# Start-up of the decoder step: the prompt and sample loads split and reordered around the first weight units, with the matching waits and first-pass statistics on the Scalar and Vector engines

A Trainium2 kernel in raw Bass, reviewed for correctness before it was run.

## The reference

~~~python
import math
import jax, jax.numpy as jnp
from jax import lax
import numpy as np
D_MODEL = 1024
BATCH = 1
SEQ = 512
DEPTH = 2
DEC_BATCH = 8
DEC_SEQ = 8
PAST_LEN = 4096
PAGE_SIZE = 128
N_MEM = 256
D_CONV = D_MODEL
CONV_W = 3
D_SG = D_MODEL
SG_GROUPS = 8
SG_GROUP_DIM = D_SG // SG_GROUPS
CHUNK = 128
X_HEADS = 4
X_HEAD_DIM = D_MODEL // X_HEADS
N_KEYS = 128
N_EXPERTS = N_KEYS * N_KEYS
PEER_HEADS = 8
PEER_TOPK = 16
PEER_QDIM = 256
PEER_HALF = PEER_QDIM // 2
PEER_BLOCK = 128
EPS = 1e-6
N_IN = 3 * D_CONV + 2 * D_SG + 2 * D_MODEL
SPLITS = (D_CONV, 2 * D_CONV, 3 * D_CONV, 3 * D_CONV + D_SG, 3 * D_CONV + 2 * D_SG,
          3 * D_CONV + 2 * D_SG + D_MODEL)
kernel_name = 'hybrid_conv_sgu_peer_decoder_step'
def _rmsnorm(x, g):
    xf = x.astype(jnp.float32)
    y = xf * lax.rsqrt(jnp.mean(xf * xf, axis=-1, keepdims=True) + EPS)
    return (y * g).astype(x.dtype)
def _layernorm(x, g, b):
    xf = x.astype(jnp.float32)
    mu = jnp.mean(xf, axis=-1, keepdims=True)
    var = jnp.mean(jnp.square(xf - mu), axis=-1, keepdims=True)
    return ((xf - mu) * lax.rsqrt(var + EPS) * g + b).astype(x.dtype)
def _spatial_gate(vn, sg_w, sg_b):
    bn, L, _ = vn.shape
    c = min(CHUNK, L)
    n = L // c
    vr = vn.reshape(bn, n, c, SG_GROUPS, SG_GROUP_DIM)
    mask = jnp.tril(jnp.ones((c, c), dtype=bool))
    w = jnp.where(mask, sg_w[:, :c, :c], 0).astype(vn.dtype)
    mixed = jnp.einsum('gts,bnsgd->bntgd', w, vr) + sg_b[:, :c].T[:, :, None].astype(vn.dtype)
    return mixed.reshape(bn, L, D_SG)
def _mixer(h, conv_buf, p):
    proj = jnp.einsum('bld,dn->bln', h, p['w_in'])
    b_g, c_g, h_a, u, v, g_a, g_b = jnp.split(proj, SPLITS, axis=-1)
    z = c_g * h_a
    L = z.shape[1]
    zp = jnp.concatenate([conv_buf.astype(z.dtype), z], axis=1)
    conv = sum(p['conv_w'][j] * zp[:, j:j + L] for j in range(CONV_W))
    new_buf = zp[:, L:]
    o_a = jnp.einsum('blc,cd->bld', b_g * conv, p['w_a_out'])
    u = jax.nn.gelu(u)
    vn = _layernorm(jax.nn.gelu(v), p['sg_ln_g'], p['sg_ln_b'])
    s = _spatial_gate(vn, p['sg_w'], p['sg_b'])
    o_b = jnp.einsum('blc,cd->bld', u * s, p['w_b_out'])
    m = jax.nn.sigmoid(g_a) * o_a + jax.nn.sigmoid(g_b) * o_b
    return jnp.einsum('bld,de->ble', m, p['w_mix_o']), new_buf, vn
def _mem_kv(mem, g_mem, w_k, w_v):
    m = _rmsnorm(mem, g_mem)
    bn = mem.shape[0]
    k = jnp.einsum('bmd,de->bme', m, w_k).reshape(bn, N_MEM, X_HEADS, X_HEAD_DIM)
    v = jnp.einsum('bmd,de->bme', m, w_v).reshape(bn, N_MEM, X_HEADS, X_HEAD_DIM)
    return k, v
def _cross_attn(h, mem_k, mem_v, w_q, w_o):
    bn, L, _ = h.shape
    q = jnp.einsum('bld,de->ble', h, w_q).reshape(bn, L, X_HEADS, X_HEAD_DIM)
    s = jnp.einsum('blhe,bmhe->bhlm', q, mem_k.astype(q.dtype)).astype(jnp.float32) / math.sqrt(X_HEAD_DIM)
    pr = jax.nn.softmax(s, axis=-1).astype(h.dtype)
    o = jnp.einsum('bhlm,bmhe->blhe', pr, mem_v.astype(h.dtype)).reshape(bn, L, D_MODEL)
    return jnp.einsum('bld,de->ble', o, w_o)
def _peer(h, w_pq, sub_keys, peer_u, peer_v):
    bn, L, D = h.shape
    t = h.reshape(-1, D)
    T = t.shape[0]
    q = jnp.einsum('td,de->te', t, w_pq).reshape(T, PEER_HEADS, 2, PEER_HALF)
    s = jnp.einsum('thpk,hpnk->thpn', q, sub_keys.astype(q.dtype)).astype(jnp.float32)
    s1, i1 = lax.top_k(s[:, :, 0], PEER_TOPK)
    s2, i2 = lax.top_k(s[:, :, 1], PEER_TOPK)
    cand = (s1[..., :, None] + s2[..., None, :]).reshape(T, PEER_HEADS, PEER_TOPK * PEER_TOPK)
    cidx = (i1[..., :, None] * N_KEYS + i2[..., None, :]).reshape(T, PEER_HEADS, PEER_TOPK * PEER_TOPK)
    top_s, pos = lax.top_k(cand, PEER_TOPK)
    idx = jnp.take_along_axis(cidx, pos, axis=-1).reshape(T, PEER_HEADS * PEER_TOPK)
    g = jax.nn.softmax(top_s, axis=-1).reshape(T, PEER_HEADS * PEER_TOPK).astype(t.dtype)
    pad = (-T) % PEER_BLOCK
    tp = jnp.pad(t, ((0, pad), (0, 0))).reshape(-1, PEER_BLOCK, D)
    ip = jnp.pad(idx, ((0, pad), (0, 0))).reshape(-1, PEER_BLOCK, PEER_HEADS * PEER_TOPK)
    gp = jnp.pad(g, ((0, pad), (0, 0))).reshape(-1, PEER_BLOCK, PEER_HEADS * PEER_TOPK)
    def block(args):
        tb, ib, gb = args
        ue = jnp.take(peer_u, ib, axis=0).astype(tb.dtype)
        a = jax.nn.gelu(jnp.einsum('td,ted->te', tb, ue))
        ve = jnp.take(peer_v, ib, axis=0).astype(tb.dtype)
        return jnp.einsum('te,ted->td', gb * a, ve)
    out = lax.map(block, (tp, ip, gp)).reshape(-1, D)[:T]
    return out.reshape(bn, L, D)
def _layer(x, conv_buf, mem_k, mem_v, p):
    mo, new_buf, vn = _mixer(_rmsnorm(x, p['g_mix']), conv_buf, p)
    x = x + mo
    x = x + _cross_attn(_rmsnorm(x, p['g_xattn']), mem_k, mem_v, p['w_xq'], p['w_xo'])
    x = x + _peer(_rmsnorm(x, p['g_ffn']), p['w_pq'], p['sub_keys'], p['peer_u'], p['peer_v'])
    return x, new_buf, vn
def setup_inputs(seed: int = 0) -> dict:
    key = jax.random.key(seed)
    ks = jax.random.split(key, 32)
    f32 = jnp.float32
    def nrm(k, shape, scale):
        return jax.random.normal(k, shape, f32) * scale
    def gain(k, shape):
        return 1.0 + 0.01 * jax.random.normal(k, shape, f32)
    return {
        'x_prompt': nrm(ks[0], (BATCH, SEQ, D_MODEL), 1.0),
        'x_sample': nrm(ks[1], (DEC_BATCH, DEC_SEQ, D_MODEL), 1.0),
        'state_conv': nrm(ks[2], (DEPTH, DEC_BATCH, CONV_W - 1, D_CONV), 0.5),
        'cache_mem_k': nrm(ks[3], (DEPTH, DEC_BATCH, N_MEM, X_HEADS, X_HEAD_DIM), 1.0),
        'cache_mem_v': nrm(ks[4], (DEPTH, DEC_BATCH, N_MEM, X_HEADS, X_HEAD_DIM), 1.0),
        'mem_prompt': nrm(ks[5], (BATCH, N_MEM, D_MODEL), 1.0),
        'g_mix': gain(ks[6], (DEPTH, D_MODEL)),
        'w_in': nrm(ks[7], (DEPTH, D_MODEL, N_IN), D_MODEL ** -0.5),
        'conv_w': nrm(ks[8], (DEPTH, CONV_W, D_CONV), CONV_W ** -0.5),
        'w_a_out': nrm(ks[9], (DEPTH, D_CONV, D_MODEL), D_CONV ** -0.5),
        'sg_ln_g': gain(ks[10], (DEPTH, D_SG)),
        'sg_ln_b': nrm(ks[11], (DEPTH, D_SG), 0.01),
        'sg_w': nrm(ks[12], (DEPTH, SG_GROUPS, CHUNK, CHUNK), CHUNK ** -0.5),
        'sg_b': 1.0 + nrm(ks[13], (DEPTH, SG_GROUPS, CHUNK), 0.01),
        'w_b_out': nrm(ks[14], (DEPTH, D_SG, D_MODEL), D_SG ** -0.5),
        'w_mix_o': nrm(ks[15], (DEPTH, D_MODEL, D_MODEL), D_MODEL ** -0.5),
        'g_xattn': gain(ks[16], (DEPTH, D_MODEL)),
        'g_mem': gain(ks[17], (DEPTH, D_MODEL)),
        'w_xq': nrm(ks[18], (DEPTH, D_MODEL, D_MODEL), D_MODEL ** -0.5),
        'w_xk': nrm(ks[19], (DEPTH, D_MODEL, D_MODEL), D_MODEL ** -0.5),
        'w_xv': nrm(ks[20], (DEPTH, D_MODEL, D_MODEL), D_MODEL ** -0.5),
        'w_xo': nrm(ks[21], (DEPTH, D_MODEL, D_MODEL), D_MODEL ** -0.5),
        'g_ffn': gain(ks[22], (DEPTH, D_MODEL)),
        'w_pq': nrm(ks[23], (DEPTH, D_MODEL, PEER_HEADS * PEER_QDIM), D_MODEL ** -0.5),
        'sub_keys': nrm(ks[24], (DEPTH, PEER_HEADS, 2, N_KEYS, PEER_HALF), PEER_HALF ** -0.5),
        'peer_u': nrm(ks[25], (DEPTH, N_EXPERTS, D_MODEL), D_MODEL ** -0.5),
        'peer_v': nrm(ks[26], (DEPTH, N_EXPERTS, D_MODEL), PEER_HEADS ** -0.5),
        'g_final': gain(ks[27], (D_MODEL,)),
    }
def reference(x_prompt, x_sample, state_conv, cache_mem_k, cache_mem_v, mem_prompt,
              g_mix, w_in, conv_w, w_a_out, sg_ln_g, sg_ln_b, sg_w, sg_b, w_b_out, w_mix_o,
              g_xattn, g_mem, w_xq, w_xk, w_xv, w_xo,
              g_ffn, w_pq, sub_keys, peer_u, peer_v, g_final):
    xp, xs = x_prompt, x_sample
    conv_p, mk_p, mv_p, conv_s, sgv_s = [], [], [], [], []
    for l in range(DEPTH):
        p = dict(g_mix=g_mix[l], w_in=w_in[l], conv_w=conv_w[l], w_a_out=w_a_out[l],
                 sg_ln_g=sg_ln_g[l], sg_ln_b=sg_ln_b[l], sg_w=sg_w[l], sg_b=sg_b[l],
                 w_b_out=w_b_out[l], w_mix_o=w_mix_o[l], g_xattn=g_xattn[l],
                 w_xq=w_xq[l], w_xo=w_xo[l], g_ffn=g_ffn[l], w_pq=w_pq[l],
                 sub_keys=sub_keys[l], peer_u=peer_u[l], peer_v=peer_v[l])
        mk, mv = _mem_kv(mem_prompt, g_mem[l], w_xk[l], w_xv[l])
        zero_buf = jnp.zeros((xp.shape[0], CONV_W - 1, D_CONV), xp.dtype)
        xp, nb_p, _ = _layer(xp, zero_buf, mk, mv, p)
        conv_p.append(nb_p)
        mk_p.append(mk)
        mv_p.append(mv)
        xs, nb_s, vn_s = _layer(xs, state_conv[l], cache_mem_k[l], cache_mem_v[l], p)
        conv_s.append(nb_s)
        sgv_s.append(vn_s)
    y_prompt = _rmsnorm(xp, g_final)
    y_sample = _rmsnorm(xs, g_final)
    new_state_conv_p = jnp.stack(conv_p)
    new_mem_k_p = jnp.stack(mk_p)
    new_mem_v_p = jnp.stack(mv_p)
    new_state_conv_s = jnp.stack(conv_s)
    new_sg_v_s = jnp.stack(sgv_s)
    return (y_prompt, y_sample, new_state_conv_p, new_mem_k_p, new_mem_v_p, new_state_conv_s, new_sg_v_s)
_drawn_inputs = setup_inputs
def setup_inputs(seed=0):
    import zlib
    import numpy as np
    out = dict(_drawn_inputs(seed))
    spreads = {}
    factors = {'sg_ln_g': 3.119,
     'sg_ln_b': 4.023,
     'sg_b': 2.93,
     'g_xattn': 3.632,
     'g_mem': 4.733,
     'g_final': 38.063,
     'g_ffn': 3.34}
    for name, (base, spread) in spreads.items():
        noise = np.random.default_rng([zlib.crc32(name.encode()), seed]).standard_normal(out[name].shape)
        drawn = base * np.exp(spread * noise) if base else spread * noise
        out[name] = __import__('jax').numpy.asarray(drawn.astype(out[name].dtype))
    for name, factor in factors.items():
        out[name] = (out[name] * factor).astype(out[name].dtype)
    return out
~~~

## The kernel before

This version passed the check below.

Parts that the change does not touch are left out, as marked.

~~~python
from contextlib import ExitStack
import concourse.bass as bass
from concourse import mybir
P = 128
DM = 1024
KC = DM // P
SEQ, NSEQ, NDEC = 512, 8, 8
NS = NSEQ * NDEC
GROUPS = [[(0, P), (1, P)], [(2, P), (3, P), (4, NS)]]
GC = 2 * P
NTILE = 5
DEPTH, CW = 2, 3
HEADS, HD, NMEM = 4, 256, 256
MC = NMEM // P
PH, NK, TOPK = 8, 128, 16
NE = NK * NK
NSEL = PH * TOPK
EPS = 1e-6
UW = 512
SLOTS = 3
BLK = 4
UF = KC * UW
GRP = 4
NU, NV = 4, 4
WRING = 4
NDIAG = 6
TSLOT = 4
LAG = 8
FIRST = 38
HEAD = 40
WIDE = 64
CLOSE = 56
OVER = 3
STEPS = 17
GATE_STEP = 15
SEGS = 8
DIAG_EARLY = 3
LOWEST = -3.0e38
# ... lines 39 to 41 left out
ALU = mybir.AluOpType
ACT = mybir.ActivationFunctionType
AX = mybir.AxisListType.X
# ... lines 45 to 149 left out
def plan_jobs():
# ... lines 151 to 155 left out
    for p in range(2 * DEPTH):
# ... lines 157 to 159 left out
        for k, (name, owner, width, cost) in enumerate(mine):
# ... lines 161 to 163 left out
            if name[1] == "ss":
                at = 6
            elif name[1] == "os" and name[2]:
                at = bank[p, "os", 0]
            else:
# ... lines 169 to 252 left out
def decoder_step(nc, A, O):
# ... lines 254 to 266 left out
    UNIT = {u: i for i, u in enumerate(units)}
    owner = dict(jobs)
    with ExitStack() as ctx:
        def sb(name, shape, dt=F32):
            return ctx.enter_context(nc.sbuf_tensor(name, shape, dt))
        def sem(name):
            s = ctx.enter_context(nc.semaphore(name))
# ... lines 274 to 276 left out
        X = sb("X", [P, NTILE, DM])
        NM = GC + NS
        RH = sb("RH", [P, KC * NM])
        RB = sb("RB", [P, 7 * DM])
        RV = sb("RV", [P, 3 * DM])
        W = sb("W", [P, SLOTS * UF])
        T = sb("T", [P, TSLOT, DM])
        urow = sb("urow", [P, NU, DM])
        vrow = sb("vrow", [P, NV, DM])
        KV = sb("KV", [P, 4 * DM])
        TMP = sb("TMP", [P, 1684])
# ... lines 288 to 292 left out
        iota_i = sb("iota_i", [P, TOPK], I32)
        eps = sb("eps", [P, 1])
        zcarry = sb("zcarry", [P, KC, CW - 1])
        PAR = sb("PAR", [6 * KC, P])
        PARC = sb("PARC", [P, 6 * KC])
        stT = sb("stT", [P, KC, 2 * NSEQ])
        zl = sb("zl", [P, KC, 2 + 2 * NSEQ])
        ssq = sb("ssq", [P, 8])
        std = sb("std", [P, 8])
        rstd = sb("rstd", [P, 8])
        bns = sb("bns", [P, NTILE, 2, 6])
# ... lines 304 to 318 left out
        SGB = sb("SGB", [KC, P])
# ... lines 320 to 325 left out
        ps = ctx.enter_context(nc.psum_tensor("ps", [P, 8, 512], F32))
        F = KC * NM
# ... lines 328 to 338 left out
        S = [RB[:, 0:2 * DM], KV[:, 0:2 * DM], RB[:, 2 * DM:4 * DM]]
        XN = RV[:, :].rearrange("p (t d) -> p t d", t=3)
        VT = XN
        mT = RV[:, 0:F].rearrange("p (c n) -> p c n", c=KC)
        PT = RV[:, 0:8 * GC].rearrange("p (i n) -> p i n", i=8)
# ... lines 344 to 352 left out
        NZ = CW - 1 + GC
# ... lines 354 to 387 left out
        pool_chain = sem("pool_chain")
        x_in = sem("x_in")
        const_done = sem("const_done")
        par_in = sem("par_in")
# ... lines 392 to 433 left out
            def __init__(self, eng, s):
                self.eng, self.s, self.n = eng, s, 0
            def mark(self, ins):
                self.n += 1
                ins.then_inc(self.s, 1)
            def wait(self):
                self.eng.wait_ge(self.s, self.n)
            def link(self, ins):
                self.mark(ins)
                self.wait()
        def await_job(eng, name):
            eng.wait_ge(job_done, JOB[name] + 1)
        def await_evac(eng, name):
            eng.wait_ge(act_evac if owner[name] == "act" else dve_evac, TURN[name])
        def tiles_to(p, i):
            return sum(len(GROUPS[q % 2]) for q in range(p)) + i + 1
        def norms_to(p, n, i):
            return 3 * tiles_to(p, -1) + n * len(GROUPS[p % 2]) + i + 1
        def layer_of(p):
            return p // 2
        def owned(engine):
            return [n for n, o in jobs if o == engine]
        LAST_SC = [(p, "sc", PH - 1) for p in range(2 * DEPTH)]
        def final_place(t):
            return XN[:, t, :] if t < 3 else RB[:, (t - 3) * DM:(t - 2) * DM] if t < 4 else RB[0:NS, DM:2 * DM]
        def topk_steps(p, i, step):
            first, after = topk_window(p, i)
            return first + round((after - first) * min(step, STEPS) / STEPS)
        def head_window(p, h):
            first = AHEAD[p, "sc", h]
            after = AHEAD[p, "sc", h + 1] if h + 1 < PH else FIRST if p == 0 else step_base(p) - OVER
            return first, after
        def turns_to(p, i, h=PH - 1):
            n = sum(PH + len(GROUPS[q % 2]) - 1 for q in range(p))
            return n + h + 1 if i == 0 else n + PH + i
        def sum_step(m):
            p = pass_of_pick(m)
            return step_base(p) + m - pick_base(p) + LAG
        def turn_of_pick(m):
            q, e = picks[m]
            return turns_to(peer_tiles[q][0], peer_tiles[q][1], e // TOPK)
        def await_sum(eng, m):
            if m in on_pe:
                eng.wait_ge(v_on_pe, pe_turn[m] + 1)
            else:
                eng.wait_ge(v_on_dve, dve_turn[m] + 1)
        block = ctx.enter_context(nc.Block())
        @block.sync
        def _(sp):
            def load_x():
                sp.dma_start(X[:, 0:4, :], A["x_prompt"][0].rearrange("(t p) d -> p t d", p=P)).then_inc(x_in, 16)
                sp.dma_start(X[0:NS, 4, :], A["x_sample"].rearrange("b l d -> (b l) d")).then_inc(x_in, 16)
            def load_vectors(p):
                l = layer_of(p)
                for i, g in enumerate(("g_mix", "g_xattn", "g_mem")):
                    sp.dma_start(PAR[i * KC:(i + 1) * KC, :], A[g][l].rearrange("(c p) -> c p", p=P)).then_inc(par_in, 16)
                sp.dma_start(PAR[3 * KC:6 * KC, :], A["conv_w"][l].rearrange("j (c p) -> (j c) p", p=P)).then_inc(par_in, 16)
                sp.dma_start(sgw, A["sg_w"][l].rearrange("g t s -> t g s")).then_inc(gat_in, 16)
                if p % 2:
                    sp.dma_start(state, A["state_conv"][l].rearrange("b j d -> (b j) d")).then_inc(st_in, 16)
                    for b in range(NSEQ):
                        sp.dma_start(sgw8[b * NDEC:(b + 1) * NDEC, :, :],
                                     A["sg_w"][l, :, 0:NDEC, 0:NDEC].rearrange("g t s -> t g s")).then_inc(sg8_in, 16)
                sp.dma_start(ln_g, A["sg_ln_g"][l].partition_broadcast(P)).then_inc(ln_in, 16)
                sp.dma_start(ln_b, A["sg_ln_b"][l].partition_broadcast(P)).then_inc(ln_in, 16)
                sp.dma_start(SGB[:, :], A["sg_b"][l]).then_inc(sgb_in, 16)
            def store_values(p):
                l = layer_of(p)
                sp.wait_ge(vn_done, tiles_to(p, 2))
                sp.dma_start(O["new_sg_v_s"][l].rearrange("b l d -> (b l) d"), VT[0:NS, 2, :]).then_inc(vn_out, 16)
                await_evac(sp, (p, "zo"))
                sp.dma_start(O["new_state_conv_p"][l].rearrange("b j d -> (b j) d"), zlo[0:2, :]).then_inc(zlo_out, 16)
                sp.dma_start(O["new_state_conv_s"][l].rearrange("b j d -> (b j) d"),
                             zlo[2:2 + 2 * NSEQ, :]).then_inc(zlo_out, 16)
            def load_memory(p):
                l = layer_of(p)
                await_evac(sp, (p, "ob", KC - 1))
                if p % 2:
                    for m in range(MC):
                        sp.dma_start(ktok[:, m, :], O["new_mem_k_p"][l, 0, m * P:(m + 1) * P].rearrange("p h e -> p (h e)")).then_inc(kv_in, 16)
                        sp.dma_start(vmem[:, m, :], O["new_mem_v_p"][l, 0, m * P:(m + 1) * P].rearrange("p h e -> p (h e)")).then_inc(kv_in, 16)
                else:
                    sp.dma_start(mem, A["mem_prompt"][0].rearrange("(m p) d -> p m d", p=P)).then_inc(mem_in, 16)
                sp.dma_start(ffn_g, A["g_ffn"][l].partition_broadcast(P)).then_inc(ffn_in, 16)
            def store_memory(p, kind, src, name, s):
                l = layer_of(p)
                for m in range(MC):
                    await_evac(sp, (p, kind, m))
                    sp.dma_start(O[name][l, 0, m * P:(m + 1) * P].rearrange("p h e -> p (h e)"), src[:, m, :]).then_inc(s, 16)
                sp.wait_ge(s, 32 * (l + 1))
            def load_subkeys(p):
                sp.dma_start(skeys, A["sub_keys"][layer_of(p)].rearrange("h i n k -> n (h i) k")).then_inc(skeys_in, 16)
            asides = []
            for p in range(2 * DEPTH):
                if p:
                    asides.append((LAST_SC[p - 1], load_vectors, (p,)))
                if p % 2:
                    asides.append(((p, "zo"), store_values, (p,)))
                asides.append(((p, "ob", KC - 1), load_memory, (p,)))
                if not p % 2:
                    asides.append(((p, "k", MC - 1), store_memory, (p, "k", ktok, "new_mem_k_p", k_out)))
                    asides.append(((p, "vv", MC - 1), store_memory, (p, "vv", vmem, "new_mem_v_p", v_out)))
                asides.append(((p, "ss") if p % 2 else (p, "s", 1), load_subkeys, (p,)))
            cols = {"c": ("w_in", 1), "h": ("w_in", 2), "b": ("w_in", 0), "u": ("w_in", 3), "v": ("w_in", 4),
                    "ga": ("w_in", 5), "gb": ("w_in", 6), "oa": ("w_a_out", 0), "ob": ("w_b_out", 0),
                    "mo": ("w_mix_o", 0), "k": ("w_xk", 0), "vv": ("w_xv", 0), "q": ("w_xq", 0),
                    "xo": ("w_xo", 0), "pq": ("w_pq", 0)}
            load_x()
            load_vectors(0)
            for i, (p, kind, n) in enumerate(units):
                if i >= SLOTS:
                    while asides and JOB[asides[0][0]] < unit_last[i - SLOTS]:
                        job, aside, args = asides.pop(0)
                        await_job(sp, job)
                        aside(*args)
                    sp.wait_ge(job_done, unit_last[i - SLOTS] + 1)
                if kind in ("kb", "vb"):
                    src = A["cache_mem_k" if kind == "kb" else "cache_mem_v"][layer_of(p), 2 * n:2 * n + 2]
                    src, dst = src.rearrange("b (m p) h e -> p (b m) (h e)", p=P), row_slot((p, kind, n))
                elif kind in ("v", "mo", "k", "vv", "xo"):
                    name, part = cols[kind]
                    src = A[name][layer_of(p), n * 4 * P:(n + 1) * 4 * P, part * DM:(part + 1) * DM].rearrange("(k p) n -> p k n", p=P)
                    dst = row_slot((p, kind, n))
                else:
                    name, part = cols[kind]
                    c0 = part * DM + n * UW
                    src = A[name][layer_of(p), :, c0:c0 + UW].rearrange("(k p) n -> p k n", p=P)
                    dst = slot((p, kind, n))
                sp.dma_start(dst, src).then_inc(unit_in[i % SLOTS], 16)
            assert not asides
            await_job(sp, LAST_SC[-1])
            sp.wait_ge(idx_done, turns_to(2 * DEPTH - 1, 0))
            sp.dma_start(ffn_g, A["g_final"].partition_broadcast(P)).then_inc(ffn_in, 16)
            for t in range(NTILE):
                sp.wait_ge(y_done, t + 1)
                dst = O["y_prompt"][0, t * P:(t + 1) * P, :] if t < 4 else O["y_sample"].rearrange("b l d -> (b l) d")
                src = final_place(t)
                sp.dma_start(dst, src).then_inc(y_out, 16)
            for s, n in ((vn_out, DEPTH), (zlo_out, 2 * DEPTH), (k_out, 2 * DEPTH), (v_out, 2 * DEPTH), (y_out, NTILE)):
                sp.wait_ge(s, 16 * n)
        @block.gpsimd
        def _(pool):
            ch = Chain(pool, pool_chain)
            ch.mark(pool.memset(ident[:, :], 0.0))
            ch.mark(pool.memset(tri[:, :], 1.0))
            ch.mark(pool.memset(tri64[:, :], 1.0))
            ch.mark(pool.memset(own[:, :], 0.0))
            ch.mark(pool.iota(iota_i[:, :], pattern=[[1, TOPK]], base=0, channel_multiplier=0))
            ch.wait()
            ch.mark(pool.affine_select(out=ident[:, :], in_=ident[:, :], compare_op=ALU.not_equal, fill=1.0,
                                       base=0, pattern=[[-1, P]], channel_multiplier=1))
            ch.mark(pool.affine_select(out=tri[:, :], in_=tri[:, :], compare_op=ALU.is_ge, fill=0.0,
                                       base=0, pattern=[[1, P]], channel_multiplier=-1))
            ch.mark(pool.tensor_copy(iota16[:, :], iota_i[:, :]))
            ch.mark(pool.memset(own[:, NS - NDEC:NS], 1.0))
            t64 = tri64[:, :].rearrange("p (b t) -> p b t", b=NSEQ)
            ch.link(pool.affine_select(out=t64, in_=t64, compare_op=ALU.is_ge, fill=0.0,
                                       base=0, pattern=[[8, 8], [1, 8]], channel_multiplier=-1))
            pool.affine_select(out=t64, in_=t64, compare_op=ALU.is_ge, fill=0.0,
                               base=0, pattern=[[-8, 8], [0, 8]], channel_multiplier=1).then_inc(const_done, 1)
# ... lines 594 to 614 left out
        def _(pe):
# ... lines 616 to 690 left out
            def trunk(p):
                l, g = layer_of(p), p % 2
                tiles = GROUPS[g]
                nt = len(tiles)
# ... lines 695 to 846 left out
        def _(act):
# ... lines 848 to 875 left out
                        act.wait_ge(w_done, groups[0])
                    if peer_tiles[q][1] == 0:
                        act.wait_ge(gate_done, PH * peer_tiles[q][0] + e // TOPK + 1)
                    ch.link(act.activation(gel[:, :], dots[:, at, :], ACT.Gelu_apprx_tanh))
                    for j in range(GRP):
                        w = act.activation(wts[:, at, j:j + 1], gel[:, j:j + 1], ACT.Copy,
                                           scale=gate[:, q % TSLOT, e + j:e + j + 1])
                    w.then_inc(w_done, 1)
                    groups[0] += 1
                diagonals_to(until)
            def diagonals_to(n):
                while diagonals[0] < len(on_pe_picks) and sum_step(on_pe_picks[diagonals[0]]) - DIAG_EARLY < n:
                    m = on_pe_picks[diagonals[0]]
                    act.wait_ge(w_done, m // GRP + 1)
                    if pe_turn[m] >= NDIAG:
                        act.wait_ge(v_on_pe, pe_turn[m] - NDIAG + 1)
                    act.activation(diag[:, pe_turn[m] % NDIAG, :], ident[:, :], ACT.Copy,
                                   scale=wts[:, m // GRP % WRING, m % GRP:m % GRP + 1]).then_inc(diag_done, 1)
                    diagonals[0] += 1
            def finished(name):
                peer_to(AHEAD[name])
                await_job(act, name)
            def emptied(name):
                peer_to(AHEAD[name])
                await_evac(act, name)
            def take(name):
                assert mine[len(seen)] == name, (mine[len(seen)], name)
                seen.append(name)
                finished(name)
            def evac(name, out, in_, func=ACT.Copy):
                take(name)
                act.activation(out, in_, func).then_inc(act_evac, 1)
            def trunk(p):
                l, g = layer_of(p), p % 2
                tiles = GROUPS[g]
                nt = len(tiles)
                def squares(n):
                    for i, (t, rows) in enumerate(tiles):
                        if n == 0 and l:
                            act.wait_ge(x_final, tiles_to(p - 2, i))
                        if n == 1:
                            finished((p, "mo", nt - 1))
                        if n == 2:
                            finished((p, "o", KC - 1))
                        if n:
                            emptied((p, "mo" if n == 1 else "xo", i))
                        ch.mark(act.activation(XN[0:rows, i, :], X[0:rows, t, :], ACT.Square, accum_out=ssq[0:rows, i:i + 1]))
                    ch.wait()
                    act.activation(std[:, 0:nt], ssq[:, 0:nt], ACT.Sqrt, bias=eps[:, :], scale=1.0 / DM).then_inc(sq_done, 1)
                evac((p, "par"), PARC[:, :], ps[:, BANK[p, "par"], 0:6 * KC])
                if g:
                    evac((p, "st"), stT[:, :, :], chunks(ps[:, BANK[p, "st"], 0:KC * 2 * NSEQ]))
                squares(0)
                for i, (t, rows) in enumerate(tiles):
                    take((p, "v", i))
                    finished((p, "n", 0, nt - 1))
                    act.activation(VT[0:rows, i, :], pt((p, "v", i), rows), ACT.Gelu_apprx_tanh).then_inc(act_evac, 1)
                act.wait_ge(ln_stat, tiles_to(p, nt - 1))
                act.activation(std[:, 0:nt], bna[:, 0:nt, 1], ACT.Sqrt, bias=eps[:, :]).then_inc(ln_std, 1)
                n = ncols(g)
                if p:
                    act.wait_ge(idx_done, turns_to(p - 1, len(GROUPS[(p - 1) % 2]) - 1 if g == 0 else 0))
                for a in range(2):
                    for c in range(BLK * a, BLK * a + BLK):
                        evac((p, "c", c), F1[:, c, 0:n], pf((p, "c", c)))
                    for c in range(BLK * a, BLK * a + BLK):
                        evac((p, "u", c), F2[:, c, 0:n], pf((p, "u", c)), ACT.Gelu_apprx_tanh)
                if g:
                    emptied((p, "h", KC - 1))
                    evac((p, "zo"), zlo, pt((p, "zo"), 2 + 2 * NSEQ))
                    act.wait_ge(zlo_out, 32 * (l + 1))
                    act.wait_ge(vn_out, 16 * (l + 1))
                emptied((p, "b", KC - 1))
                for a in range(2):
                    for c in range(BLK * a, BLK * a + BLK):
                        evac((p, "ga", c), mT[:, c, 0:n], pf((p, "ga", c)), ACT.Sigmoid)
                    for c in range(BLK * a, BLK * a + BLK):
                        if a:
                            emptied((p, "ob", c - BLK))
                        evac((p, "gb", c), cs[c % BLK][:, 0:n], pf((p, "gb", c)), ACT.Sigmoid)
                if not g:
                    emptied((p, "ob", KC - 1))
                    act.wait_ge(mem_in, 16 * (l + 1))
                    for m in range(MC):
                        ch.mark(act.activation(RB[:, (2 + m) * DM:(3 + m) * DM], mem[:, m, :], ACT.Square,
                                               accum_out=ssq[:, 5 + m:6 + m]))
                    ch.wait()
                    act.activation(std[:, 5:7], ssq[:, 5:7], ACT.Sqrt, bias=eps[:, :], scale=1.0 / DM).then_inc(mem_std, 1)
                squares(1)
                if not g:
                    for m in range(MC):
                        evac((p, "k", m), ktok[:, m, :], pt((p, "k", m)))
                    for m in range(MC):
                        evac((p, "vv", m), vmem[:, m, :], pt((p, "vv", m)))
                for c in range(KC):
                    evac((p, "q", c), qT[:, c, 0:n], pf((p, "q", c)))
                def exps(i, rows, name):
                    take(name)
                    act.wait_ge(max_done, tiles_to(p, i))
                    if i >= 2:
                        finished((p, "pt", i - 2))
                    for h in range(HEADS):
                        e = act.activation(probs[i % 2][0:rows, h * NMEM:(h + 1) * NMEM],
                                           pt(name, rows)[:, h * NMEM:(h + 1) * NMEM], ACT.Exp,
                                           bias=nmax[0:rows, i, h:h + 1], scale=1.0 / 16.0,
                                           accum_out=rsum[0:rows, i, h:h + 1])
                    e.then_inc(act_evac, 1)
                def evac_probs(i):
                    evac((p, "pt", i), PT[:, :, i * P:(i + 1) * P], chunks(pt((p, "pt", i))))
                def evac_keys(b):
                    evac((p, "kb", b, 0), kbT[b % 2][:, :, 0:P], chunks(pt((p, "kb", b, 0))))
                exps(0, P, (p, "s", 0))
                exps(1, P, (p, "s", 1))
                evac_probs(0)
                if g:
                    evac_keys(0)
                evac_probs(1)
                if g:
                    for b in range(1, NSEQ):
                        evac_keys(b)
                    exps(2, NS, (p, "ss"))
                if not g:
                    act.wait_ge(k_out, 32 * (l + 1))
                for c in range(KC):
                    evac((p, "o", c), oT[:, c, 0:GC], ps[:, BANK[p, "o", c], 0:GC])
                if g:
                    evac((p, "os", NSEQ - 1), probs[0][0:NS, :], pt((p, "os", 0), NS))
                squares(2)
                for h in range(PH):
                    for c in queries_before(h):
                        evac((p, "pq", c), qp[c // 2 % 4][:, c % 2, 0:n], pf((p, "pq", c)))
                    name = (p, "sc", h)
                    take(name)
                    finished((p, "sk", 1))
                    for i, (t, rows) in enumerate(tiles):
                        e = act.activation(S[i][0:rows, h * 256:(h + 1) * 256],
                                           ps[0:rows, BANK[name] + i // 2, i % 2 * 256:i % 2 * 256 + 256], ACT.Copy)
                    e.then_inc(act_evac, 1)
                    if h:
                        head_exp(p, h - 1)
                peer_to(head_window(p, PH - 1)[1] - 1)
                head_exp(p, PH - 1)
            for p in range(2 * DEPTH):
                if not p:
                    act.wait_ge(const_done, 2)
                    act.wait_ge(x_in, 32)
                trunk(p)
            assert len(seen) == len(mine)
            peer_to(step_base(2 * DEPTH))
            act.wait_ge(x_final, len(peer_tiles))
            for t in range(NTILE):
                rows = NS if t == 4 else P
                ch.mark(act.activation(final_place(t), X[0:rows, t, :], ACT.Square, accum_out=ssq[0:rows, t:t + 1]))
            ch.wait()
            act.activation(std[:, 0:NTILE], ssq[:, 0:NTILE], ACT.Sqrt, bias=eps[:, :], scale=1.0 / DM).then_inc(sq_done, 1)
        @block.vector
        def _(dve):
            ch = Chain(dve, dve_chain)
            mine, seen, steps = owned("dve"), [], [0]
            def finish(q):
                t, rows = peer_tiles[q][2:]
                if rows < P:
                    half = T[0:rows, q % TSLOT, :]
                    ch.link(dve.tensor_copy(half, X[rows:P, t, :]))
                    ch.mark(dve.memset(X[rows:P, t, :], 0.0))
                    ch.link(dve.tensor_tensor(X[0:rows, t, :], X[0:rows, t, :], half, ALU.add))
                dve.sem_inc(x_final, 1)
            def merge(k):
                first, after, bank, step = spans[k]
                q = picks[after - 1][0]
                t = peer_tiles[q][2]
                dve.wait_ge(v_on_pe, max(pe_turn[m] for m in on_pe if on_pe[m] == k) + 1)
                before = [dve_turn[m] for m in dve_turn if sum_step(m) < step]
                if before:
                    dve.wait_ge(v_on_dve, before[-1] + 1)
                dve.tensor_tensor(X[:, t, :], X[:, t, :], ps[:, bank:bank + 2, :].rearrange("p a n -> p (a n)"),
                                  ALU.add).then_inc(merged, 1)
                dve.wait_ge(merged, k + 1)
                if after - 1 in tile_last:
                    finish(q)
            def dot(m):
                q, e = picks[m]
                n = m // GRP
                if m % GRP == 0 and n >= WRING:
                    dve.wait_ge(w_done, n - WRING + 1)
                dve.wait_ge(u_in[m % NU], 16 * (m // NU + 1))
                dve.tensor_tensor_reduce(urow[:, m % NU, :], urow[:, m % NU, :], T[:, q % TSLOT, :], 1.0, 0.0,
                                         ALU.mult, ALU.add, dots[:, n % WRING, m % GRP:m % GRP + 1]).then_inc(u_read, 1)
            def sum_up(m):
                q, e = picks[m]
                t = peer_tiles[q][2]
                dve.wait_ge(w_done, m // GRP + 1)
                dve.wait_ge(v_in[m % NV], 16 * (m // NV + 1))
                if dve_turn[m]:
                    dve.wait_ge(v_on_dve, dve_turn[m])
# ... lines 1071 to 1112 left out
            def top_k(p, i):
# ... lines 1114 to 1158 left out
                ch.link(dve.scalar_tensor_tensor(out=sel[r, 0, :], in0=sel[r, 0, :], scalar=float(NK), in1=sel[r, 1, :],
                                                 op0=ALU.mult, op1=ALU.add))
                ins = dve.tensor_scalar(idx[r, kept, :], sel[r, 0, :], float(NE * layer_of(p)), None, ALU.add)
                half = NSEL * rows // P
                if rows < P:
# ... lines 1164 to 1178 left out
            def top_head(p, h):
# ... lines 1180 to 1224 left out
                ch.link(dve.scalar_tensor_tensor(out=sel[:, 0, where], in0=sel[:, 0, where], scalar=float(NK), in1=sel[:, 1, where],
                                                 op0=ALU.mult, op1=ALU.add))
                dve.tensor_scalar(idx[:, kept, where], sel[:, 0, where], float(NE * layer_of(p)), None, ALU.add).then_inc(idx_done, 1)
                breathe()
                if h:
                    weigh_head(p, h - 1)
                breathe()
            def trunk(p):
                l, g = layer_of(p), p % 2
                tiles = GROUPS[g]
                nt = len(tiles)
# ... lines 1236 to 1238 left out
                def norm(k):
                    dve.wait_ge(sq_done, 3 * p + k + 1)
                    ch.link(dve.reciprocal(rstd[:, 0:nt], std[:, 0:nt]))
                    if k == 2:
                        dve.wait_ge(ffn_in, 16 * (p + 1))
# ... lines 1244 to 1279 left out
                dve.wait_ge(ln_std, p + 1)
                ch.link(dve.reciprocal(rstd[:, 0:nt], std[:, 0:nt]))
                dve.wait_ge(ln_in, 32 * (p + 1))
                for i, (t, rows) in enumerate(tiles):
# ... lines 1284 to 1356 left out
                if not g:
                    dve.wait_ge(mem_std, l + 1)
                    ch.link(dve.reciprocal(rstd[:, 5:7], std[:, 5:7]))
                    for m in range(MC):
                        ins = dve.tensor_scalar(mem[:, m, :], mem[:, m, :], rstd[:, 5 + m:6 + m], None, ALU.mult)
# ... lines 1362 to 1373 left out
                    ch.link(dve.tensor_reduce(rmax[0:rows, i, :], pt(name, rows).rearrange("p (h m) -> p h m", h=HEADS), AX, ALU.max))
                    dve.tensor_scalar(nmax[0:rows, i, :], rmax[0:rows, i, :], -1.0 / 16.0, None, ALU.mult).then_inc(max_done, 1)
                def only(b):
                    return own[:, NS - (b + 1) * NDEC:2 * NS - (b + 1) * NDEC].unsqueeze(1).to_broadcast([P, KC, NS])
                def normalise(i, rows, name):
                    emptied(name)
                    ch.link(dve.reciprocal(rinv[0:rows, i, :], rsum[0:rows, i, :]))
                    pr = probs[i % 2][0:rows, :].rearrange("p (h m) -> p h m", h=HEADS)
                    dve.tensor_tensor(pr, pr, rinv[0:rows, i, :].unsqueeze(2).to_broadcast([rows, HEADS, NMEM]), ALU.mult).then_inc(prob_done, 1)
                maxima(0, P, (p, "s", 0))
                maxima(1, P, (p, "s", 1))
                if g:
                    emptied((p, "q", KC - 1))
                    for b in range(NSEQ):
                        dve.tensor_tensor(qS[b], qT[:, :, GC:GC + NS], only(b), ALU.mult).then_inc(qs_done, 1)
                normalise(0, P, (p, "s", 0))
                normalise(1, P, (p, "s", 1))
                if g:
                    for b in range(NSEQ):
                        take((p, "kb", b, 1))
                        done(dve.tensor_copy(kbT[b % 2][:, :, P:2 * P], chunks(pt((p, "kb", b, 1)))))
                    maxima(2, NS, (p, "ss"))
                    normalise(2, NS, (p, "ss"))
                    take((p, "pt", 2))
                    for b in range(NSEQ):
                        ins = dve.tensor_tensor(pS[b], chunks(pt((p, "pt", 2)))[:, :, 0:NS], only(b), ALU.mult)
                        ins.then_inc(ps_done, 1)
                    dve.wait_ge(ps_done, NSEQ * (l + 1))
                    dve.sem_inc(dve_evac, 1)
                    take((p, "ot"))
                    done(dve.tensor_copy(oT[:, :, GC:NM], chunks(ps[:, BANK[p, "ot"], :])))
                add_to_x("xo")
                for i in range(2):
                    take((p, "sk", i))
                    if not g:
                        dve.wait_ge(v_out, 32 * (l + 1))
                    done(dve.tensor_copy(skT[:, 8 * i:8 * i + 8, :], chunks(pt((p, "sk", i)))))
                norm(2)
                for h in range(PH):
                    top_head(p, h)
                weigh_head(p, PH - 1)
            ch.mark(dve.memset(eps[:, :], EPS))
            ch.mark(dve.memset(ssq[:, :], 1.0))
            ch.mark(dve.memset(std[:, :], 1.0))
            ch.mark(dve.memset(bna[:, :, :], 1.0))
            ch.mark(dve.memset(X[NS:P, 4, :], 0.0))
            ch.wait()
            dve.wait_ge(const_done, 1)
            dve.sem_inc(const_done, 1)
            dve.wait_ge(x_in, 32)
            for p in range(2 * DEPTH):
                trunk(p)
            assert len(seen) == len(mine)
            peer_to(step_base(2 * DEPTH))
            dve.wait_ge(sq_done, 3 * 2 * DEPTH + 1)
            ch.link(dve.reciprocal(rstd[:, 0:NTILE], std[:, 0:NTILE]))
            dve.wait_ge(ffn_in, 16 * (2 * DEPTH + 1))
            for t in range(NTILE):
                rows = NS if t == 4 else P
                dve.scalar_tensor_tensor(out=final_place(t), in0=X[0:rows, t, :], scalar=rstd[0:rows, t:t + 1],
                                         in1=ffn_g[0:rows, :], op0=ALU.mult, op1=ALU.mult).then_inc(y_done, 1)
_INS = ["x_prompt", "x_sample", "state_conv", "cache_mem_k", "cache_mem_v", "mem_prompt", "g_mix", "w_in", "conv_w",
        "w_a_out", "sg_ln_g", "sg_ln_b", "sg_w", "sg_b", "w_b_out", "w_mix_o", "g_xattn", "g_mem", "w_xq", "w_xk",
        "w_xv", "w_xo", "g_ffn", "w_pq", "sub_keys", "peer_u", "peer_v", "g_final"]
_OUTS = [("y_prompt", (1, SEQ, DM)), ("y_sample", (NSEQ, NDEC, DM)),
         ("new_state_conv_p", (DEPTH, 1, CW - 1, DM)), ("new_mem_k_p", (DEPTH, 1, NMEM, HEADS, HD)),
         ("new_mem_v_p", (DEPTH, 1, NMEM, HEADS, HD)), ("new_state_conv_s", (DEPTH, NSEQ, CW - 1, DM)),
         ("new_sg_v_s", (DEPTH, NSEQ, NDEC, DM))]
def kernel(**inputs):
    import numpy as _np
    import concourse.bacc as _bacc
    from concourse import mybir as _mybir
    from concourse.bass_utils import run_bass_kernel_spmd as _run
    nc = _bacc.Bacc("TRN2", target_bir_lowering=False, num_devices=1)
    arrays, ins, outs = {}, {}, {}
    for name in _INS:
        a = _np.ascontiguousarray(inputs[name])
        arrays[f"in_{name}_dram"] = a
        ins[name] = nc.dram_tensor(f"in_{name}_dram", a.shape, _mybir.dt.from_np(a.dtype), kind="ExternalInput").ap()
    for name, shape in _OUTS:
        outs[name] = nc.dram_tensor(f"out_{name}_dram", shape, F32, kind="ExternalOutput").ap()
    decoder_step(nc, ins, outs)
    r = _run(nc, [arrays], core_ids=[0])
    return tuple(r.results[0][f"out_{name}_dram"] for name, _ in _OUTS)
~~~

## The change

The change shortens the time before the first pass starts computing. Pass 0 needs only prompt tiles 0 and 1, so these are loaded first. The remaining prompt tiles, the sample tile and the late vectors are queued behind the first two weight units. The Scalar engine runs a small Sqrt early to bring in its table, and in pass 0 it computes the squares before it evacuates the transposed parameters. Both compute engines wait for the rest of X only when pass 1 begins.

~~~diff
--- before.py
+++ after.py
@@ -479,17 +479,24 @@
                 eng.wait_ge(v_on_dve, dve_turn[m] + 1)
         block = ctx.enter_context(nc.Block())
         @block.sync
         def _(sp):
-            def load_x():
-                sp.dma_start(X[:, 0:4, :], A["x_prompt"][0].rearrange("(t p) d -> p t d", p=P)).then_inc(x_in, 16)
+            def load_x(t):
+                x = A["x_prompt"][0, t * P:(t + 2) * P, :].rearrange("(t p) d -> p t d", p=P)
+                sp.dma_start(X[:, t:t + 2, :], x).then_inc(x_in, 16)
+            def load_sample():
                 sp.dma_start(X[0:NS, 4, :], A["x_sample"].rearrange("b l d -> (b l) d")).then_inc(x_in, 16)
             def load_vectors(p):
+                load_early(p)
+                load_late(p)
+            def load_early(p):
                 l = layer_of(p)
                 for i, g in enumerate(("g_mix", "g_xattn", "g_mem")):
                     sp.dma_start(PAR[i * KC:(i + 1) * KC, :], A[g][l].rearrange("(c p) -> c p", p=P)).then_inc(par_in, 16)
                 sp.dma_start(PAR[3 * KC:6 * KC, :], A["conv_w"][l].rearrange("j (c p) -> (j c) p", p=P)).then_inc(par_in, 16)
                 sp.dma_start(sgw, A["sg_w"][l].rearrange("g t s -> t g s")).then_inc(gat_in, 16)
+            def load_late(p):
+                l = layer_of(p)
                 if p % 2:
                     sp.dma_start(state, A["state_conv"][l].rearrange("b j d -> (b j) d")).then_inc(st_in, 16)
                     for b in range(NSEQ):
                         sp.dma_start(sgw8[b * NDEC:(b + 1) * NDEC, :, :],
@@ -537,11 +544,15 @@
             cols = {"c": ("w_in", 1), "h": ("w_in", 2), "b": ("w_in", 0), "u": ("w_in", 3), "v": ("w_in", 4),
                     "ga": ("w_in", 5), "gb": ("w_in", 6), "oa": ("w_a_out", 0), "ob": ("w_b_out", 0),
                     "mo": ("w_mix_o", 0), "k": ("w_xk", 0), "vv": ("w_xv", 0), "q": ("w_xq", 0),
                     "xo": ("w_xo", 0), "pq": ("w_pq", 0)}
-            load_x()
-            load_vectors(0)
+            load_x(0)
+            load_early(0)
             for i, (p, kind, n) in enumerate(units):
+                if i == 2:
+                    load_late(0)
+                    load_x(2)
+                    load_sample()
                 if i >= SLOTS:
                     while asides and JOB[asides[0][0]] < unit_last[i - SLOTS]:
                         job, aside, args = asides.pop(0)
                         await_job(sp, job)
@@ -921,12 +932,17 @@
                             emptied((p, "mo" if n == 1 else "xo", i))
                         ch.mark(act.activation(XN[0:rows, i, :], X[0:rows, t, :], ACT.Square, accum_out=ssq[0:rows, i:i + 1]))
                     ch.wait()
                     act.activation(std[:, 0:nt], ssq[:, 0:nt], ACT.Sqrt, bias=eps[:, :], scale=1.0 / DM).then_inc(sq_done, 1)
+                if p == 0:
+                    squares(0)
+                elif p == 1:
+                    act.wait_ge(x_in, 48)
                 evac((p, "par"), PARC[:, :], ps[:, BANK[p, "par"], 0:6 * KC])
                 if g:
                     evac((p, "st"), stT[:, :, :], chunks(ps[:, BANK[p, "st"], 0:KC * 2 * NSEQ]))
-                squares(0)
+                if p:
+                    squares(0)
                 for i, (t, rows) in enumerate(tiles):
                     take((p, "v", i))
                     finished((p, "n", 0, nt - 1))
                     act.activation(VT[0:rows, i, :], pt((p, "v", i), rows), ACT.Gelu_apprx_tanh).then_inc(act_evac, 1)
@@ -1017,9 +1033,10 @@
                 head_exp(p, PH - 1)
             for p in range(2 * DEPTH):
                 if not p:
                     act.wait_ge(const_done, 2)
-                    act.wait_ge(x_in, 32)
+                    act.activation(std[:, 7:8], eps[:, :], ACT.Sqrt)
+                    act.wait_ge(x_in, 16)
                 trunk(p)
             assert len(seen) == len(mine)
             peer_to(step_base(2 * DEPTH))
             act.wait_ge(x_final, len(peer_tiles))
@@ -1419,10 +1436,12 @@
             ch.mark(dve.memset(X[NS:P, 4, :], 0.0))
             ch.wait()
             dve.wait_ge(const_done, 1)
             dve.sem_inc(const_done, 1)
-            dve.wait_ge(x_in, 32)
+            dve.wait_ge(x_in, 16)
             for p in range(2 * DEPTH):
+                if p == 1:
+                    dve.wait_ge(x_in, 48)
                 trunk(p)
             assert len(seen) == len(mine)
             peer_to(step_base(2 * DEPTH))
             dve.wait_ge(sq_done, 3 * 2 * DEPTH + 1)
~~~

## The check

The check is the build for the chip, then a run in the instruction-level simulator with its race detector on. The run must end, and the outputs must be finite and agree with the reference within bounds. The ways it can end:

A. it passes
B. a data race: two accesses to the same memory (SBUF, PSUM or DRAM) that nothing orders, a PSUM bank conflict among them
C. a semaphore race: a wait that different increments can meet, or an increment or clear that is not ordered with a wait and can change what the wait sees
D. deadlock or hang: instructions wait on each other for ever, whether the build finds the cycle, the simulator stops, or the run times out
E. NaN or inf turns up in an output or on the way
F. wrong values: finite, but they differ from the reference by more than the check allows
G. a read of memory that was never written or still holds another tile's data, or an access out of bounds
H. the build refuses the kernel: no space, an operand or instruction that the hardware rules do not allow, or a check of the builder such as low-precision accumulation
I. the chip stops the program with an error

## The review, before the run

**x_in (most at risk).** Three DMAs now increment it: `load_x(0)`, `load_x(2)` and `load_sample()`, 16 each and 48 in total. The waits are 16 and then 48 on ACT, and 16 and then 48 on DVE. The old code had two DMAs and waited for 32 on both engines, which is the full total.

The 48 waits can be met only by all three DMAs, so tiles 2, 3 and 4 are sound in pass 1. The 16 wait is sound only if the other two DMAs cannot increment before `load_x(0)` has finished.

Tracing SP from the start:
- It issues `load_x(0)`, the five DMAs of `load_early(0)`, and the DMAs of units 0 and 1.
- At `if i == 2:` it issues `load_late(0)`, `load_x(2)` and `load_sample()`.
- The first wait in the loop is under `if i >= SLOTS`, and SLOTS is 3. `load_late(0)` has no wait either, and p = 0 skips its odd-pass branch.

SP therefore waits on nothing between the first and last x_in DMA, and all three may be in flight together. The Trainium skill's "DMA: Bandwidth & Descriptors" says that a shared queue does not order completions, and that up to 16 engines post their increments separately. A mix such as 10 from `load_x(0)` and 6 from `load_sample()` also reaches 16. Even a whole later DMA can reach it.

After that wait ACT runs Square on `X[0:rows, t, :]` for t = 0 and 1, and nothing else protects those bytes. Two 4 MiB weight units (`UF` = 4096 fp32 on 128 partitions is 2 MiB per unit at minimum) in between make the bad order unlikely in time, but they are not an order.

**Other shared semaphores, for comparison.** `unit_in[i % SLOTS]`, `u_in[m % NU]` and `v_in[m % NV]` have one semaphore per slot. `ln_in`, `zlo_out`, `k_out` and `y_out` are waited at the full total issued so far. The partial wait on x_in is the only visible one of its kind.

**Pass 0 order on ACT.** `squares(0)` now comes before the evacuation of `(p, "par")`. It needs only X, XN, ssq, std and eps, and with n = 0 and l = 0 it waits for no job, so it adds no cycle. `sq_done` no longer implies that PARC is written in pass 0. DVE's reads of PARC therefore need their own `act_evac` wait, and that code is not shown. This is the second doubt.

**Early Sqrt.** `act.activation(std[:, 7:8], eps[:, :], ACT.Sqrt)` follows `act.wait_ge(const_done, 2)`. DVE raises the second count after `ch.wait()` on its memsets of eps and std. Column 7 is not among the visible uses, which are 0 to 4 and 5 to 6. Safe.

**X layout.** `A["x_prompt"][0, t * P:(t + 2) * P, :]` gives [128, 2, 1024], which matches `X[:, t:t + 2, :]`. `load_sample` writes rows 0 to 63 of tile 4 and the DVE memset writes rows 64 to 127, so they are disjoint. Pass 0 uses tiles 0 and 1, and apart from the loads and that DVE memset no visible code touches tiles 2 to 4 before the 48 waits.

**Late vectors.** `ln_in` and `sgb_in` keep their counts and arrive later. SP does not block before them, so there is no deadlock. For p ≥ 1, `load_vectors` issues the same DMAs in the same order as before.

**Numerics and build.** The arithmetic is the same, and no new operand form appears. The closure references to `load_early` and `load_late` resolve when called.

**Least trust:** `act.wait_ge(x_in, 16)` and `dve.wait_ge(x_in, 16)`, with three unordered DMAs on one semaphore.

A 0.13, B 0.09, C 0.72, D 0.01, E 0.01, F 0.01, G 0.01, H 0.01, I 0.01

Forecast: C

## The result

The version failed with a semaphore race.

~~~text
SemaphoreRace: Activation (I-17533) waits for semaphore $109 x_in >= 16, which can be met by SP (I-52) (incremented it to 16) and also by SP (I-64) (incremented it to 48): on hardware the wait may pass after either.
~~~

## The repair

A later version passed the same check. Against the failing version:

~~~diff
--- before.py
+++ after.py
@@ -381,18 +381,19 @@
             return ap.rearrange("p (c n) -> p c n", c=KC)
         job_done = sem("job_done")
         act_evac = sem("act_evac")
         dve_evac = sem("dve_evac")
         unit_in = [sem(f"unit_in{i}") for i in range(SLOTS)]
         act_chain = sem("act_chain")
         dve_chain = sem("dve_chain")
         pool_chain = sem("pool_chain")
         x_in = sem("x_in")
+        x_rest = sem("x_rest")
         const_done = sem("const_done")
         par_in = sem("par_in")
         gat_in = sem("gat_in")
         sg8_in = sem("sg8_in")
         sg8_rep = sem("sg8_rep")
         st_in = sem("st_in")
         ln_in = sem("ln_in")
         sgb_in = sem("sgb_in")
         sq_done = sem("sq_done")
@@ -476,21 +477,21 @@
             if m in on_pe:
                 eng.wait_ge(v_on_pe, pe_turn[m] + 1)
             else:
                 eng.wait_ge(v_on_dve, dve_turn[m] + 1)
         block = ctx.enter_context(nc.Block())
         @block.sync
         def _(sp):
             def load_x(t):
                 x = A["x_prompt"][0, t * P:(t + 2) * P, :].rearrange("(t p) d -> p t d", p=P)
-                sp.dma_start(X[:, t:t + 2, :], x).then_inc(x_in, 16)
+                sp.dma_start(X[:, t:t + 2, :], x).then_inc(x_rest if t else x_in, 16)
             def load_sample():
-                sp.dma_start(X[0:NS, 4, :], A["x_sample"].rearrange("b l d -> (b l) d")).then_inc(x_in, 16)
+                sp.dma_start(X[0:NS, 4, :], A["x_sample"].rearrange("b l d -> (b l) d")).then_inc(x_rest, 16)
             def load_vectors(p):
                 load_early(p)
                 load_late(p)
             def load_early(p):
                 l = layer_of(p)
                 for i, g in enumerate(("g_mix", "g_xattn", "g_mem")):
                     sp.dma_start(PAR[i * KC:(i + 1) * KC, :], A[g][l].rearrange("(c p) -> c p", p=P)).then_inc(par_in, 16)
                 sp.dma_start(PAR[3 * KC:6 * KC, :], A["conv_w"][l].rearrange("j (c p) -> (j c) p", p=P)).then_inc(par_in, 16)
                 sp.dma_start(sgw, A["sg_w"][l].rearrange("g t s -> t g s")).then_inc(gat_in, 16)
@@ -930,19 +931,19 @@
                             finished((p, "o", KC - 1))
                         if n:
                             emptied((p, "mo" if n == 1 else "xo", i))
                         ch.mark(act.activation(XN[0:rows, i, :], X[0:rows, t, :], ACT.Square, accum_out=ssq[0:rows, i:i + 1]))
                     ch.wait()
                     act.activation(std[:, 0:nt], ssq[:, 0:nt], ACT.Sqrt, bias=eps[:, :], scale=1.0 / DM).then_inc(sq_done, 1)
                 if p == 0:
                     squares(0)
                 elif p == 1:
-                    act.wait_ge(x_in, 48)
+                    act.wait_ge(x_rest, 32)
                 evac((p, "par"), PARC[:, :], ps[:, BANK[p, "par"], 0:6 * KC])
                 if g:
                     evac((p, "st"), stT[:, :, :], chunks(ps[:, BANK[p, "st"], 0:KC * 2 * NSEQ]))
                 if p:
                     squares(0)
                 for i, (t, rows) in enumerate(tiles):
                     take((p, "v", i))
                     finished((p, "n", 0, nt - 1))
                     act.activation(VT[0:rows, i, :], pt((p, "v", i), rows), ACT.Gelu_apprx_tanh).then_inc(act_evac, 1)
@@ -1434,19 +1435,19 @@
             ch.mark(dve.memset(std[:, :], 1.0))
             ch.mark(dve.memset(bna[:, :, :], 1.0))
             ch.mark(dve.memset(X[NS:P, 4, :], 0.0))
             ch.wait()
             dve.wait_ge(const_done, 1)
             dve.sem_inc(const_done, 1)
             dve.wait_ge(x_in, 16)
             for p in range(2 * DEPTH):
                 if p == 1:
-                    dve.wait_ge(x_in, 48)
+                    dve.wait_ge(x_rest, 32)
                 trunk(p)
             assert len(seen) == len(mine)
             peer_to(step_base(2 * DEPTH))
             dve.wait_ge(sq_done, 3 * 2 * DEPTH + 1)
             ch.link(dve.reciprocal(rstd[:, 0:NTILE], std[:, 0:NTILE]))
             dve.wait_ge(ffn_in, 16 * (2 * DEPTH + 1))
             for t in range(NTILE):
                 rows = NS if t == 4 else P
                 dve.scalar_tensor_tensor(out=final_place(t), in0=X[0:rows, t, :], scalar=rstd[0:rows, t:t + 1],
~~~

## Which parts matter

Each of these was run through the same check:

- only the part of the repair at lines 390 to 390 (from `const_done = sem("const_done")`) of the failing version: failed with a semaphore race, as before
- the repair without its part at lines 485 to 487 (from `sp.dma_start(X[:, t:t + 2, :], x).then_inc(x_in, 16)`) of the failing version: failed with a semaphore race, as before
- the repair without its part at lines 939 to 939 (from `act.wait_ge(x_in, 48)`) of the failing version: deadlocked ("DeadlockException: Deadlock detected! / simulate(): machine quiescent with 5 timeline(s) still parked — deadlock: /   core 0 I-11215: parked on SemWait { wait: SyncWait { sync_type: semaphore, id: 120, ant_name: Some("xn_done"), wait_mode: sem_ge_imm, wait_value: Some(7), wait_reg: None }, receive_overhead_ns: 12 }")
- the repair without its part at lines 1443 to 1443 (from `dve.wait_ge(x_in, 48)`) of the failing version: deadlocked ("DeadlockException: Deadlock detected! / simulate(): machine quiescent with 5 timeline(s) still parked — deadlock: /   core 0 I-11204: parked on SemWait { wait: SyncWait { sync_type: semaphore, id: 115, ant_name: Some("sg8_rep"), wait_mode: sem_ge_imm, wait_value: Some(1), wait_reg: None }, receive_overhead_ns: 12 }")

## Why

**The fault.** Three DMAs in the failing version increment one semaphore, `x_in`, by 16 each. They are `load_x(0)`, `load_x(2)` and `load_sample()`. ACT and DVE each wait for it twice, first at 16 and later at 48.

The 48 is the full total, so only all three DMAs together can meet it. The 16 is a partial count. It is meant to say that tiles 0 and 1 have landed, but any 16 increments satisfy it.

It would be sound only if the second DMA could not be issued before the first had finished. SP waits on nothing between them. The block under `if i == 2:` stands before `if i >= SLOTS:`, SLOTS is 3, and `load_late(0)` contains no wait for p = 0. All three DMAs can therefore be in flight together.

**The message.** Assume that each DMA takes one consecutive instruction number from I-52.
- `load_x(0)` is I-52.
- The five DMAs of `load_early(0)` are I-53 to I-57.
- Units 0 and 1 are I-58 and I-59.
- The three DMAs of `load_late(0)` are I-60 to I-62.
- `load_x(2)` is I-63 and `load_sample()` is I-64.

This fits the report: I-52 took the count to 16 and I-64 took it to 48. In the simulated run the first DMA did reach 16 first. The detector objects because nothing forces that order.

**The repair.** It adds `x_rest`, moves the two later DMAs onto it, and turns both waits for 48 into `wait_ge(x_rest, 32)`. Now `x_in` has one DMA, so 16 means that all of it has landed. `x_rest` has two DMAs and is waited at their total, 32. This cures the fault, because the ambiguous count no longer exists.

**What the part runs decide.**
- The declaration alone fails as before, since nothing uses the new semaphore.
- Without the moved increments, the repair still fails with the race. This is the part that removes it.
- Without the ACT wait, the version deadlocks. In code order, ACT's wait for 48 comes before pass 1's `squares(0)`, and DVE's pass 1 `norm(0)` needs `sq_done` at 4, which that call would raise. `x_in` stops at 16, so ACT never passes. The printed waiter wants `xn_done` at 7. By `norms_to(1, 0, 0)` = 3 × 2 + 0 + 0 + 1 that is pass 1's first normalised tile, if `xn_done` counts those; its lines are left out.
- Without the DVE wait, the version also deadlocks. DVE stops at `x_in` 48 before `trunk(1)`. The printed waiter wants `sg8_rep`, whose increment is left out; a DVE increment inside `trunk(1)` would fit.

The two changed waits do not remove the race. They keep the waits matched to the moved increments.

**Not involved.** The early Sqrt, the earlier `squares(0)` in pass 0 and the split of `load_vectors` are unchanged in the passing version.

**Not settled.** DVE has the same wait for 16 but is not named in the message. The output does not say why I-64 is named rather than I-63, and no data race was reported before the stop.

## On a chip

The fault could do harm on a chip. The Trainium skill's "DMA: Bandwidth & Descriptors" says that a DMA's engines post their increments separately and that two in-flight DMAs sharing a semaphore can satisfy a wait early, with stale partitions observed on trn2; here ACT's Square could then read parts of X tiles 0 and 1 before they land. Some engines would have to run ahead through two weight units while another still works on `load_x(0)`, and nothing shown says how often that happens.

## The review in hindsight

The review was right. The deciding step was tracing SP between the first and last `x_in` DMA: "SP therefore waits on nothing between the first and last x_in DMA, and all three may be in flight together." It compared the wait for 16 with the total of 48, and it named `act.wait_ge(x_in, 16)`, with DVE's wait for 16, as what it trusted least; the ACT wait is the one the tool reported. It also declined to treat the weight units in between as an order.

There is one slip in its arithmetic. It writes of "Two 4 MiB weight units" and, in the same sentence, of 2 MiB per unit. UF is 8 × 512 = 4096 fp32, and over 128 partitions that is 2 MiB per unit, so 4 MiB is the size of both together. The argument does not rest on it.

Its second doubt, that `sq_done` no longer implies a written PARC in pass 0, is closed by the repaired version, which keeps that order and passes.

## What to carry to other kernels

When one load is split into several DMAs so that work can start early, check every wait on their semaphore: do not trust a wait below the total issued if another DMA on that semaphore can start before that count has been reached. Issue order on one queue, or large transfers in between, does not order completion. Give the early part its own semaphore, and move increments and waits together, since a wait left at the old total hangs, as two runs here show.
